# A change to a kernel

A Trainium2 kernel in raw Bass. Each change is traced through the code before it is run; then its result is given, and at the end why.

## The inputs

From the reference program:

~~~python
D_MODEL = 2048
BATCH = 1
SEQ = 256
DEPTH = 1
HEAD_DIM = 128
A_HEADS = 8
A_WIDTH = A_HEADS * HEAD_DIM
IDX_HEADS = 16
IDX_DIM = 64
TOPK_MAX = 256
B_HEADS = 4
B_WIDTH = B_HEADS * 2 * HEAD_DIM
Q_BLOCK = 128
ROPE_THETA = 10000.0
NORM_EPS = 1e-6
SUBLN_EPS = 1e-5
SPLIT_SIZES = (
    A_WIDTH, A_WIDTH, A_WIDTH, A_WIDTH,
    IDX_HEADS * IDX_DIM, IDX_DIM, IDX_HEADS,
    B_WIDTH, B_WIDTH, B_WIDTH, B_WIDTH,
    D_MODEL, D_MODEL,
)
IN_COLS = sum(SPLIT_SIZES)
kernel_name = 'hybrid_dsa_diffattn_gated_merge'
_drawn_inputs = setup_inputs
def setup_inputs(seed: int = 0) -> dict:
    key = jax.random.key(seed)
    ks = jax.random.split(key, 16)
    f32 = jnp.float32
    x = jax.random.normal(ks[0], (BATCH, SEQ, D_MODEL), f32)
    positions = jnp.broadcast_to(jnp.arange(SEQ, dtype=jnp.int32), (BATCH, SEQ))
    norm_gain = 1.0 + 0.02 * jax.random.normal(ks[1], (DEPTH, D_MODEL), f32)
    w_in = jax.random.normal(ks[2], (DEPTH, D_MODEL, IN_COLS), f32) * D_MODEL ** -0.5
    a_q_gain = 1.0 + 0.02 * jax.random.normal(ks[3], (DEPTH, HEAD_DIM), f32)
    a_k_gain = 1.0 + 0.02 * jax.random.normal(ks[4], (DEPTH, HEAD_DIM), f32)
    b_q_gain = 1.0 + 0.02 * jax.random.normal(ks[5], (DEPTH, HEAD_DIM), f32)
    b_k_gain = 1.0 + 0.02 * jax.random.normal(ks[6], (DEPTH, HEAD_DIM), f32)
    lambda_q1 = 0.1 * jax.random.normal(ks[7], (DEPTH, HEAD_DIM), f32)
    lambda_k1 = 0.1 * jax.random.normal(ks[8], (DEPTH, HEAD_DIM), f32)
    lambda_q2 = 0.1 * jax.random.normal(ks[9], (DEPTH, HEAD_DIM), f32)
    lambda_k2 = 0.1 * jax.random.normal(ks[10], (DEPTH, HEAD_DIM), f32)
    b_subln_gain = 1.0 + 0.02 * jax.random.normal(ks[11], (DEPTH, 2 * HEAD_DIM), f32)
    w_o_a = jax.random.normal(ks[12], (DEPTH, A_WIDTH, D_MODEL), f32) * A_WIDTH ** -0.5
    w_o_b = jax.random.normal(ks[13], (DEPTH, B_WIDTH, D_MODEL), f32) * B_WIDTH ** -0.5
    w_out = jax.random.normal(ks[14], (DEPTH, D_MODEL, D_MODEL), f32) * D_MODEL ** -0.5
    return {'x': x, 'positions': positions, 'norm_gain': norm_gain, 'w_in': w_in,
            'a_q_gain': a_q_gain, 'a_k_gain': a_k_gain, 'b_q_gain': b_q_gain, 'b_k_gain': b_k_gain,
            'lambda_q1': lambda_q1, 'lambda_k1': lambda_k1, 'lambda_q2': lambda_q2, 'lambda_k2': lambda_k2,
            'b_subln_gain': b_subln_gain, 'w_o_a': w_o_a, 'w_o_b': w_o_b, 'w_out': w_out}
def setup_inputs(seed=0):
    import zlib
    import numpy as np
    out = dict(_drawn_inputs(seed))
    spreads = {}
    factors = {'norm_gain': 4.18,
     'a_q_gain': 8.0,
     'a_k_gain': 8.0,
     'b_q_gain': 8.0,
     'b_k_gain': 8.0,
     'lambda_k1': 57.728,
     'lambda_q2': 7.039,
     'lambda_k2': 4.773,
     'b_subln_gain': 27.199,
     'lambda_q1': 8.0}
    for name, (base, spread) in spreads.items():
        noise = np.random.default_rng([zlib.crc32(name.encode()), seed]).standard_normal(out[name].shape)
        drawn = base * np.exp(spread * noise) if base else spread * noise
        out[name] = __import__('jax').numpy.asarray(drawn.astype(out[name].dtype))
    for name, factor in factors.items():
        out[name] = (out[name] * factor).astype(out[name].dtype)
    return out
~~~

## The kernel

This version passes the check below. Parts that the changes do not touch are left out, as marked.

~~~python
from contextlib import ExitStack
import concourse.bass as bass
from concourse import mybir
from concourse.alu_op_type import AluOpType as ALU
ACT = mybir.ActivationFunctionType
F32 = mybir.dt.float32
F32R = mybir.dt.float32r
I32 = mybir.dt.int32
P = 128
D = 2048
S = 256
RT = S // P
KT = D // P
HD = 128
IDX_HEADS, IDX_DIM = 16, 64
TOPK = S // 4
A_HEADS, B_HEADS = 8, 4
NORM_EPS, SUBLN_EPS = 1e-6, 1e-5
LAMBDA_INIT = 0.2
SCALE = HD ** -0.5
IDX_SCALE = IDX_HEADS ** -0.5 * IDX_DIM ** -0.5
CW = 512
CK = 8
RING = 4
KIWI = IDX_DIM + IDX_HEADS
A_W = A_HEADS * HD
COL = {}
# ... lines 28 to 30 left out
    COL[_name] = _at
    _at += _width
IN_COLS = _at
C_QI, C_QK, C_V, C_G, C_M = 0, 2, 10, 14, 18
C_O = 26
U_O = C_O * CK
U_W = U_O + 8 * 4
U_END = U_W + 4 * CK
C_INDEX = 11
U_TOPK = 15 * CK
U_A = 16 * CK
U_B = U_A + 4 * A_HEADS
U_OGT = U_B + 8 * B_HEADS
U_KIWI = 16
NEG = -1.0e30
MARK = -3.0e38
# ... lines 47 to 49 left out
ROUND = 12582912.0
PI_BELOW = 3.1415925
HALF_PI = 1.5707963267948966
def build_layer(nc, x, positions, inv_freq, norm_gain, w_in, a_q_gain, a_k_gain, b_q_gain, b_k_gain,
# ... lines 54 to 56 left out
    with ExitStack() as ctx:
        place = [-(-nc.sbuf_base // 64) * 64]
        def sb(name, shape, dt=F32, at=None):
            size = 4
            for n in shape[1:]:
                size *= n
            offset = place[0] if at is None else at
            if at is None:
                place[0] += -(-size // 64) * 64
                assert place[0] <= nc.sbuf_usable_end, (name, place[0])
            return nc.alloc_sbuf_tensor_at(name, shape, dt, offset=offset)
        def sem(name):
            return ctx.enter_context(nc.semaphore(name))
# ... lines 70 to 75 left out
        qkT = sb("qkT", [P, 5 * 8, S])
        ogT_hi = sb("ogT_hi", [P, KT, S], F32R, at=qk_at)
        ogT_lo = sb("ogT_lo", [P, KT, S], F32R, at=qk_at + 4 * KT * S)
        QI, QA, KA, QB, KB = 0, 8, 16, 24, 32
# ... lines 80 to 83 left out
        xr = m[:, 0, :].rearrange("p (r d) -> p r d", r=RT)
# ... lines 85 to 91 left out
        QB_COLS = 3 * P
# ... lines 93 to 104 left out
        sub_gain = sb("sub_gain", [P, 2 * HD])
# ... lines 106 to 108 left out
        pos_i = sb("pos_i", [P, RT], I32)
        pos_f = sb("pos_f", [P, RT])
        half = sb("half", [P, 8])
        small = sb("small", [P, 96])
        ss_x, ms_x, rstd = small[:, 0:2], small[:, 2:4], small[:, 4:6]
        ss_h, ms_h, r_h = small[:, 8:16], small[:, 16:24], small[:, 24:32]
        lam_s, lam_e, neg_lam = small[:, 32:34], small[:, 34:36], small[:, 36:37]
        max_s, neg_max, sum_p = small[:, 40:44], small[:, 44:48], small[:, 48:52]
        inv_p, mix = small[:, 52:56], small[:, 56:58]
        ss_o, ms_o, r_o, f_o = small[:, 60:62], small[:, 62:64], small[:, 64:66], small[:, 66:68]
        v0 = v[:, 0, :]
        gains = v0[:, 0:512].rearrange("p (i d) -> p i d", i=4)
        lams = v0[:, 512:1024].rearrange("p (i d) -> p i d", i=4)
        lam_prod = v0[:, 1024:1280].rearrange("p (i d) -> p i d", i=2)
        v1 = v[:, 1, :]
        freq = v1[:, 0:64]
        def phases(n):
            return v1[:, 64 + 128 * n:192 + 128 * n]
        ang, turns, red1, red2, red3, red4, absr, sin_t, cos_t, nsin_t = (phases(n) for n in range(10))
        kst = v1[:, 1408:1568].rearrange("p (r n) -> p r n", r=RT)
        k_cos = v1[:, 1568:1696].rearrange("p (r n) -> p r n", r=RT)
# ... lines 130 to 135 left out
        ps = ctx.enter_context(nc.psum_tensor("ps", [P, 8, CW], F32))
        T0, S0 = 4, 6
        x_landed = [sem(f"x_landed_{i}") for i in range(4)]
        consts_landed = sem("consts_landed")
        gain_landed = sem("gain_landed")
        kiwi_landed = sem("kiwi_landed")
        raw_landed = [sem(f"raw_landed_{i}") for i in range(RING)]
        res_landed = sem("res_landed")
        out_landed = sem("out_landed")
        ident_ready = sem("ident_ready")
        causal_ready = sem("causal_ready")
        pool_wrote = sem("pool_wrote")
        hi_ready, lo_ready, unit_done = sem("hi_ready"), sem("lo_ready"), sem("unit_done")
        kiwi_hi_ready, kiwi_lo_ready, kiwi_done = sem("kiwi_hi_ready"), sem("kiwi_lo_ready"), sem("kiwi_done")
        chunk_out, tail_out = sem("chunk_out"), sem("tail_out")
        split_T, split_hi, split_lo = sem("split_T"), sem("split_hi"), sem("split_lo")
        gainT_psum, gainT_ready = sem("gainT_psum"), sem("gainT_ready")
        reduced, sin_ready, tables_ready = sem("reduced"), sem("sin_ready"), sem("tables_ready")
        lam_sums, lam_exps = sem("lam_sums"), sem("lam_exps")
        x_squares, rstd_ready = sem("x_squares"), sem("rstd_ready")
        h_squares, r_h_ready, rope_done = sem("h_squares"), sem("r_h_ready"), sem("rope_done")
        qk_transposed, qkT_ready = sem("qk_transposed"), sem("qkT_ready")
        kiwi_out, ki_roped, ki_transposed, kiT_ready = (sem("kiwi_out"), sem("ki_roped"),
                                                        sem("ki_transposed"), sem("kiT_ready"))
        idx_scores, idx_relu, idx_added = sem("idx_scores"), sem("idx_relu"), sem("idx_added")
        scores, neg_max_ready, probs_ready = sem("scores"), sem("neg_max_ready"), sem("probs_ready")
        probsT_psum, probsT_ready, heads_psum, og_ready = (sem("probsT_psum"), sem("probsT_ready"),
                                                           sem("heads_psum"), sem("og_ready"))
        mixed = sem("mixed")
        o_squares, r_o_ready = sem("o_squares"), sem("r_o_ready")
        gates_ready = sem("gates_ready")
# ... lines 167 to 170 left out
        def _(sp):
            def load_x(j):
                sp.dma_start(xr[:, :, j * CW:(j + 1) * CW],
                             x_rows[:, :, j * CW:(j + 1) * CW]).then_inc(x_landed[j], 16)
            def load(slot, u, weights, k0, col):
                if not isinstance(u, int) or u >= RING:
                    sp.wait_ge(lo_ready, u - (RING - 1))
                src = weights[0][k0 * P:(k0 + 2) * P, bass.ds(col, CW)].rearrange("(k p) n -> p k n", p=P)
                sp.dma_start(raw[:, slot], src).then_inc(raw_landed[slot], 16)
            def load_chunk(c, col):
                for i in range(CK):
                    load(i % RING, c * CK + i, w_in, 2 * i, col)
            for i in range(CK):
                if i % 2 == 0 and i < 4:
                    load_x(i // 2)
                if i == 4:
                    load_x(2)
                    load_x(3)
                load(i % RING, i, w_in, 2 * i, COL["qi"])
            for n in range(1, 2):
                load_chunk(C_QI + n, COL["qi"] + n * CW)
                if n == 1:
                    sp.dma_start(kiwi_raw, w_in[0][:, COL["kiwi"]:COL["kiwi"] + KIWI]
                                 .rearrange("(k p) n -> p k n", p=P)).then_inc(kiwi_landed, 16)
            with sp.Fori(0, 2) as branch:
                with sp.Fori(0, 4) as n:
                    load_chunk(C_QK + branch * 4 + n, branch * COL["qb"] + n * CW)
            for c, name in ((C_V, "va"), (C_V + 2, "vb"), (C_G, "ga"), (C_G + 2, "gb")):
                with sp.Fori(0, 2) as n:
                    load_chunk(n + c, n * CW + COL[name])
            with sp.Fori(0, 8) as n:
                load_chunk(n + C_M, n * CW + COL["ma"])
            for n in range(4):
                for b, weights in enumerate((w_o_a, w_o_b)):
                    for i in range(4):
                        load(i, U_O + 8 * n + 4 * b + i, weights, 2 * i, n * CW)
                if n == 0:
                    sp.wait_ge(split_lo, 16)
                    sp.dma_start(g[:, :, :], x_rows).then_inc(res_landed, 16)
            for n in range(4):
                for i in range(CK):
                    load(i % RING, U_W + CK * n + i, w_out, 2 * i, n * CW)
            for n in range(4):
                sp.wait_ge(tail_out, 8 + n + 1)
                sp.dma_start(out_rows[:, :, n * CW:(n + 1) * CW],
                             g[:, :, n * CW:(n + 1) * CW]).then_inc(out_landed, 16)
            sp.wait_ge(out_landed, 4 * 16)
        @block.gpsimd
        def _(pool):
            nc.gpsimd.memset(ident[:, :], 0.0).then_inc(pool_wrote, 1)
            nc.gpsimd.memset(bias_b[:, :], 0.0).then_inc(pool_wrote, 1)
            nc.gpsimd.memset(half[:, :], -0.5).then_inc(pool_wrote, 1)
            pool.wait_ge(pool_wrote, 3)
            nc.gpsimd.affine_select(out=ident[:, :], in_=ident[:, :], compare_op=ALU.not_equal, fill=1.0,
                                    base=0, pattern=[[-1, P]], channel_multiplier=1).then_inc(ident_ready, 1)
            for start in (0, 2 * P):
                blk = bias_b[:, start:start + P]
                last = nc.gpsimd.affine_select(out=blk, in_=blk, compare_op=ALU.is_ge, fill=NEG, base=0,
                                               pattern=[[-1, P]], channel_multiplier=1)
            last.then_inc(causal_ready, 1)
            wrote = [3]
            def root(out, mean, total, n, width, eps):
                nc.gpsimd.tensor_scalar(mean, total, 1.0 / n, eps, ALU.mult, ALU.add).then_inc(pool_wrote, 1)
                wrote[0] = wrote[0] + 1
                pool.wait_ge(pool_wrote, wrote[0])
                return nc.gpsimd.tensor_tensor(out, mean, half[:, 0:width], ALU.pow)
            pool.wait_ge(x_squares, 1)
            root(rstd, ms_x, ss_x, D, RT, NORM_EPS).then_inc(rstd_ready, 1)
            for n in range(8):
                pool.wait_ge(h_squares, n + 1)
                root(r_h, ms_h, ss_h, HD, 8, NORM_EPS).then_inc(r_h_ready, 1)
            for h in range(B_HEADS):
                pool.wait_ge(o_squares, h + 1)
                root(r_o, ms_o, ss_o, 2 * HD, RT, SUBLN_EPS).then_inc(r_o_ready, 1)
        @block.tensor
        def _(pe):
            mm = nc.tensor.matmul
            def unit(u, slot, k0, s_hi, s_lo, bank, first, last):
                pe.wait_ge(lo_ready, u + 1)
                for j in range(2):
                    for r in range(RT):
                        a_hi = s_hi[:, k0 + j, r * P:(r + 1) * P]
                        a_lo = s_lo[:, k0 + j, r * P:(r + 1) * P]
                        o = ps[:, bank + r, :]
                        mm(o, a_hi, hi[:, slot, j], start=first and j == 0, stop=False)
                        mm(o, a_hi, lo[:, slot, j], start=False, stop=False)
                        ins = mm(o, a_lo, hi[:, slot, j], start=False, stop=last and j == 1)
                ins.then_inc(unit_done, 1)
            def w_in_unit(c, i, parity):
                if isinstance(c, int) and c == 0:
                    pe.wait_ge(split_lo, i + 1)
                if i == 0 and (not isinstance(c, int) or c >= 2):
                    pe.wait_ge(chunk_out, c - 1)
                unit(c * CK + i, i % RING, 2 * i, hT_hi, hT_lo, 2 * parity, i == 0, i == CK - 1)
            def transpose_roped(n):
                pe.wait_ge(rope_done, n + 1)
                if not isinstance(n, int) or n > 0:
                    pe.wait_ge(qkT_ready, n)
                for b in range(4):
                    for r in range(RT):
                        o = ps[:, T0 + b // 2, (b % 2) * S + r * P:(b % 2) * S + (r + 1) * P]
                        ins = nc.tensor.transpose(o, roped[:, r, b * P:(b + 1) * P], ident[:, :])
                ins.then_inc(qk_transposed, 1)
            def transpose_step(rows, bank):
                for b in range(2):
                    for r in range(RT):
                        o = ps[:, bank, b * S + r * P:b * S + (r + 1) * P]
                        ins = nc.tensor.transpose(o, rows(b, r), ident[:, :])
                ins.then_inc(split_T, 1)
# ... lines 280 to 282 left out
            def transpose_x(n):
                if n % 2 == 0:
                    pe.wait_ge(x_landed[n // 2], 16)
                if n >= 4:
                    pe.wait_ge(split_lo, n - 3)
                transpose_step(lambda b, r: xr[:, r, (2 * n + b) * P:(2 * n + b + 1) * P], 4 + n % 4)
# ... lines 289 to 327 left out
            def index_scores(h):
                if h < 2:
                    pe.wait_ge(kiT_ready, 1)
                    pe.wait_ge(qkT_ready, 2)
                else:
                    pe.wait_ge(idx_relu, h - 1)
                a = (h % 2) * IDX_DIM
                q = qkT[a:a + IDX_DIM, QI + h // 2, :]
                k = kiT[a:a + IDX_DIM, :]
                o = ps[:, S0 + h % 2, :]
                mm(o[:, 0:P], q[:, 0:P], k[:, 0:P], start=True, stop=True)
                mm(o[:, P:P + S], q[:, P:S], k[:, :], start=True, stop=True).then_inc(idx_scores, 1)
            def qk_scores(q_block, k_block, bank):
                o = ps[:, bank, :]
                mm(o[:, 0:P], qkT[:, q_block, 0:P], qkT[:, k_block, 0:P], start=True, stop=True)
                mm(o[:, P:P + S], qkT[:, q_block, P:S], qkT[:, k_block, :],
                   start=True, stop=True).then_inc(scores, 1)
            def transpose_probs(src, head):
                for b in range(3):
                    ins = nc.tensor.transpose(ps[:, T0 + head % 2, b * P:(b + 1) * P],
                                              src[:, b * P:(b + 1) * P], ident[:, :])
                ins.then_inc(probsT_psum, 1)
            def weighted_values(pT, bank, col, width):
                o = ps[:, bank, :]
                mm(o[:, 0:width], pT[:, 0:P], v[:, 0, col:col + width], start=True, stop=True)
                mm(o[:, width:2 * width], pT[:, P:2 * P], v[:, 0, col:col + width], start=True, stop=False)
                mm(o[:, width:2 * width], pT[:, 2 * P:3 * P], v[:, 1, col:col + width],
                   start=False, stop=True).then_inc(heads_psum, 1)
            for c in range(10, C_O):
                for i in range(CK):
# ... lines 358 to 377 left out
                    if U_B <= u < U_OGT:
# ... lines 379 to 386 left out
                        if step == 5:
                            pe.wait_ge(probsT_ready, A_HEADS + h + 1)
                            weighted_values(probsT[h % 2], S0, A_W + 2 * h * HD, 2 * HD)
                    if u >= U_OGT and i % 2 == 0:
                        n = (u - U_OGT) // 2
                        pe.wait_ge(og_ready, A_HEADS + B_HEADS)
# ... lines 393 to 396 left out
            def merged_step(t):
                if t % 2 == 0:
                    pe.wait_ge(merged, t // 2 + 1)
                pe.wait_ge(split_lo, 16 + t - 1)
                transpose_step(lambda b, r: stage[:, r, (2 * (t % 2) + b) * P:(2 * (t % 2) + b + 1) * P],
                               T0 + t % 2)
            for n in range(4):
                for branch in range(2):
                    for i in range(4):
                        u = U_O + 8 * n + 4 * branch + i
                        if n > 0 and branch == 0 and i >= 2:
                            merged_step(2 * (n - 1) + i - 2)
                        if i == 0:
                            if n == 0:
                                pe.wait_ge(chunk_out, C_O - 1 + branch)
                            else:
                                pe.wait_ge(tail_out, 2 * n - 1 + branch)
                        if n == 0 and i == 0:
                            pe.wait_ge(split_lo, 8 + 4 * (branch + 1))
                        unit(u, i, 8 * branch + 2 * i, ogT_hi, ogT_lo, 2 * branch, i == 0, i == 3)
            for n in range(4):
                for i in range(CK):
                    if n == 0 and i in (2, 3):
                        merged_step(6 + i - 2)
                    if i == 0:
                        pe.wait_ge(tail_out, 6 + n + 1)
                    if n == 0 and i in (0, 6, 7):
                        pe.wait_ge(split_lo, {0: 22, 6: 23, 7: 24}[i])
                    unit(U_W + CK * n + i, i % RING, 2 * i, hT_hi, hT_lo, 2 * (n % 2), i == 0, i == CK - 1)
        @block.scalar
        def _(act):
            activation = nc.scalar.activation
            act.dma_start(gain_rows[:, :], norm_gain[0].rearrange("(k p) -> k p", p=P)).then_inc(gain_landed, 16)
            act.dma_start(pos_i[:, :], positions[0].rearrange("(r p) -> p r", p=P),
                          allow_slow_non_contiguous=True).then_inc(consts_landed, 16)
            act.dma_start(freq, inv_freq[0].partition_broadcast(P)).then_inc(consts_landed, 16)
            for i, row in enumerate((a_q_gain, a_k_gain, b_q_gain, b_k_gain)):
                act.dma_start(gains[:, i], row[0].partition_broadcast(P)).then_inc(consts_landed, 16)
            for i, row in enumerate((lambda_q1, lambda_k1, lambda_q2, lambda_k2)):
                act.dma_start(lams[:, i], row[0].partition_broadcast(P)).then_inc(consts_landed, 16)
            act.dma_start(sub_gain[:, :], b_subln_gain[0].partition_broadcast(P)).then_inc(consts_landed, 16)
            def split_hi_step(t, dst, k0, bank):
                act.wait_ge(split_T, t + 1)
                activation(dst[:, bass.ds(k0, 2), :], ps[:, bank, :].rearrange("p (k s) -> p k s", k=2),
                           ACT.Copy).then_inc(split_hi, 1)
            act.wait_ge(gainT_psum, 1)
            activation(gainT[:, :], ps[:, 0, 0:KT], ACT.Copy).then_inc(gainT_ready, 1)
            act.wait_ge(gainT_ready, 1)
            def x_hi(t):
                act.wait_ge(split_T, t + 1)
                for b in range(2):
                    k = 2 * t + b
                    ins = activation(hT_hi[:, k, :], ps[:, 4 + t % 4, b * S:(b + 1) * S], ACT.Copy,
                                     scale=gainT[:, k:k + 1])
                ins.then_inc(split_hi, 1)
            def make_hi(u, slot, turn):
                act.wait_ge(raw_landed[slot], turn * 16 + 16)
                if not isinstance(u, int) or u >= RING:
                    act.wait_ge(unit_done, u - (RING - 1))
                activation(hi[:, slot], raw[:, slot], ACT.Copy).then_inc(hi_ready, 1)
            def make_hi_ahead(c, i):
                make_hi(c * CK + (i + RING), i % RING, c * 2 + (i // RING + 1))
            def chunk_to(c, dst, func=ACT.Copy):
                parity = c[1] if isinstance(c, tuple) else c % 2
                c = c[0] if isinstance(c, tuple) else c
                act.wait_ge(unit_done, c * CK + CK)
                for r in range(RT):
                    ins = activation(dst(r), ps[:, 2 * parity + r, :], func, scale=rstd[:, r:r + 1])
                ins.then_inc(chunk_out, 1)
            def qk_chunk(n, parity, norm, first=False):
                if not first:
                    act.wait_ge(rope_done, n)
                chunk_to((n, parity), lambda r: stage[:, r, :])
                if norm:
                    act.wait_ge(chunk_out, n + 1)
                    for r in range(RT):
                        for h in range(4):
                            at = slice(h * HD, (h + 1) * HD)
                            j = 4 * r + h
                            ins = activation(swapped[:, r, at], stage[:, r, at], ACT.Square,
                                             accum_out=ss_h[:, j:j + 1])
                    ins.then_inc(h_squares, 1)
            def qkT_out(n):
                act.wait_ge(qk_transposed, n + 1)
                activation(qkT[:, bass.ds(n * 4, 4), :],
                           ps[:, T0:T0 + 2, :].rearrange("p a (b s) -> p (a b) s", b=2),
                           ACT.Copy).then_inc(qkT_ready, 1)
            for u in range(CK):
                if u % 2 == 0:
                    x_hi(u)
                    x_hi(u + 1)
                make_hi(u, u % RING, u // RING)
            for r in range(RT):
                junk = qkT[:, 8 * r:8 * r + 8, :].rearrange("p a b -> p (a b)")
                ins = activation(junk, xr[:, r, :], ACT.Square, accum_out=ss_x[:, r:r + 1])
            ins.then_inc(x_squares, 1)
            act.wait_ge(reduced, 1)
            activation(sin_t, red4, ACT.Sin).then_inc(sin_ready, 1)
            activation(cos_t, absr, ACT.Sin, scale=-1.0, bias=HALF_PI).then_inc(sin_ready, 1)
            act.wait_ge(lam_sums, 1)
            activation(lam_e, lam_s, ACT.Exp).then_inc(lam_exps, 1)
            for i in range(4, CK):
                make_hi_ahead(0, i)
            for i in range(CK):
                if i == 0:
                    act.wait_ge(rstd_ready, 1)
                    qk_chunk(0, 0, norm=False, first=True)
                    act.wait_ge(kiwi_landed, 16)
                    activation(kiwi_hi[:, :, :], kiwi_raw, ACT.Copy).then_inc(kiwi_hi_ready, 1)
                if i == 7:
                    qkT_out(0)
                make_hi_ahead(1, i)
            for c in (2, 3):
                for i in range(CK):
                    if i == 0:
                        qk_chunk(c - 1, (c - 1) % 2, norm=c == 3)
                    if c == 2 and i == 1:
                        act.wait_ge(kiwi_done, 1)
                        for r in range(RT):
                            ins = activation(kst[:, r, :], ps[:, S0 + r, 0:KIWI], ACT.Copy, scale=rstd[:, r:r + 1])
                        ins.then_inc(kiwi_out, 1)
                    if c == 3 and i == 1:
                        act.wait_ge(ki_transposed, 1)
                        activation(kiT[:, :], ps[:, S0, 0:S], ACT.Copy).then_inc(kiT_ready, 1)
# ... lines 521 to 523 left out
            with act.Fori(0, 3) as pair:
                for parity in range(2):
                    c = pair * 2 + (4 + parity)
                    for i in range(CK):
                        if i == 0:
                            qk_chunk(c - 1, 1 - parity, norm=True)
                        if i == 7:
                            qkT_out(c - 1)
                        make_hi_ahead(c, i)
            def exps(tile, buf, n):
                act.wait_ge(neg_max_ready, tile + 1)
                for t, at in enumerate((slice(0, P), slice(P, QB_COLS))):
                    j = 2 * n + t
                    ins = activation(probs[buf][:, at], masked[buf][:, at], ACT.Exp, scale=SCALE,
                                     bias=neg_max[:, j:j + 1], accum_out=sum_p[:, j:j + 1])
                ins.then_inc(probs_ready, 1)
            def probsT_out(head, buf):
                act.wait_ge(probsT_psum, head + 1)
                activation(probsT[buf], ps[:, T0 + buf, 0:QB_COLS], ACT.Copy).then_inc(probsT_ready, 1)
            for c in range(10, C_O):
                for i in range(CK):
                    u = c * CK + i
                    if i == 0:
                        if c == 10:
                            qk_chunk(9, 1, norm=True)
                        elif c <= C_G:
                            at = (c - 1 - C_V) * CW
# ... lines 551 to 554 left out
                        else:
                            at = (c - 1 - C_M) * CW
                            chunk_to(c - 1, lambda r: m[:, r, at:at + CW],
                                     ACT.Sigmoid if c == C_O - 1 else ACT.Copy)
                    if c == 10 and i == 7:
                        qkT_out(9)
                    if C_INDEX <= c < C_INDEX + 4 and i % 2 == 0:
                        h = 4 * (c - C_INDEX) + i // 2
                        act.wait_ge(idx_scores, h + 1)
                        if h >= 2:
                            act.wait_ge(idx_added, h - 1)
                        else:
                            act.wait_ge(rope_done, 10)
                        activation(rel[h % 2], ps[:, S0 + h % 2, 0:QB_COLS], ACT.Relu).then_inc(idx_relu, 1)
                    if U_A <= u < U_B:
                        h, step = divmod(u - U_A, 4)
                        if step == 0:
                            exps(h, h % 2, h % 2)
                        if step == 2:
                            probsT_out(h, h % 2)
                    if U_B <= u < U_OGT:
                        h, step = divmod(u - U_B, 8)
                        if step == 0:
                            for n in range(2):
                                exps(A_HEADS + 2 * h + n, n, n)
                        if step == 4:
                            probsT_out(A_HEADS + h, h % 2)
                        if step == 5:
                            act.wait_ge(heads_psum, A_HEADS + h + 1)
                            for t in range(RT):
                                ins = activation(masked[t][:, 0:2 * HD], ps[:, S0, t * 2 * HD:(t + 1) * 2 * HD],
                                                 ACT.Square, scale=inv_p[:, t:t + 1], accum_out=ss_o[:, t:t + 1])
                            ins.then_inc(o_squares, 1)
                    if u >= U_OGT and i % 2 == 0:
                        n = (u - U_OGT) // 2
                        split_hi_step(8 + n, ogT_hi, 2 * n, T0 + n % 2)
                        if n >= 1 and n <= 6:
                            act.wait_ge(chunk_out, C_M + n)
                            part = m[:, :, (n - 1) * CW:n * CW]
                            activation(part, part, ACT.Sigmoid).then_inc(gates_ready, 1)
                    make_hi_ahead(c, i)
            def merged_hi(t):
                split_hi_step(16 + t, hT_hi, 2 * t, T0 + t % 2)
            for u in range(U_O, U_END):
                if u == U_O:
                    chunk_to(C_O - 1, lambda r: m[:, r, 7 * CW:8 * CW], ACT.Sigmoid)
                n, step = divmod(u - U_O, 8)
                if 1 <= n <= 4 and step in (2, 3):
                    merged_hi(2 * (n - 1) + step - 2)
                if u + RING < U_END:
                    make_hi(u + RING, u % RING, u // RING + 1)
        @block.vector
        def _(dve):
            tt, stt, ts = nc.vector.tensor_tensor, nc.vector.scalar_tensor_tensor, nc.vector.tensor_scalar
            wrote = [0]
            def mark(ins):
                ins.then_inc(dve_wrote, 1)
                wrote[0] = wrote[0] + 1
            def settle():
                dve.wait_ge(dve_wrote, wrote[0])
            def split_lo_step(t, dst, src_hi, k0, bank):
                dve.wait_ge(split_hi, t + 1)
                tt(dst[:, bass.ds(k0, 2), :], ps[:, bank, :].rearrange("p (k s) -> p k s", k=2),
                   src_hi[:, bass.ds(k0, 2), :].bitcast(F32), ALU.subtract).then_inc(split_lo, 1)
            def reduce_phases():
                dve.wait_ge(consts_landed, 11 * 16)
                mark(nc.vector.tensor_copy(pos_f[:, :], pos_i[:, :]))
                mark(tt(lam_prod[:, 0], lams[:, 0], lams[:, 1], ALU.mult))
                mark(tt(lam_prod[:, 1], lams[:, 2], lams[:, 3], ALU.mult))
                settle()
                for r in range(RT):
                    mark(ts(ang[:, r * 64:(r + 1) * 64], freq, pos_f[:, r:r + 1], None, ALU.mult))
                nc.vector.reduce_sum(lam_s, lam_prod, axis=mybir.AxisListType.X).then_inc(lam_sums, 1)
                settle()
                mark(ts(turns, ang, 1.0 / 6.283185307179586, ROUND, ALU.mult, ALU.add))
                settle()
                mark(ts(red1, turns, ROUND, None, ALU.subtract))
                settle()
                mark(stt(red2, red1, -TWO_PI_1, ang, ALU.mult, ALU.add))
                settle()
                mark(stt(red3, red1, -TWO_PI_2, red2, ALU.mult, ALU.add))
                settle()
                mark(stt(turns, red1, -TWO_PI_3, red3, ALU.mult, ALU.add))
                settle()
                mark(ts(red4, turns, PI_BELOW, -PI_BELOW, ALU.min, ALU.max))
                settle()
                stt(absr, red4, -1.0, red4, ALU.mult, ALU.max).then_inc(reduced, 1)
            def make_tables():
                dve.wait_ge(sin_ready, 2)
                mark(ts(nsin_t, sin_t, -1.0, None, ALU.mult))
                settle()
                half_shape = [P, 4, HD // 2]
                for r in range(RT):
                    c_r, s_r, ns_r = (t[:, r * 64:(r + 1) * 64] for t in (cos_t, sin_t, nsin_t))
                    for b in range(2):
                        half_b, other = slice(b * 64, b * 64 + 64), slice(64 - b * 64, 128 - b * 64)
                        mark(tt(tab_c[:, :, r, half_b], gains[:, :, half_b],
                                c_r.unsqueeze(1).to_broadcast(half_shape), ALU.mult))
                        mark(tt(tab_s[:, :, r, half_b], gains[:, :, other],
                                (ns_r if b == 0 else s_r).unsqueeze(1).to_broadcast(half_shape), ALU.mult))
                        mark(nc.vector.tensor_copy(tab_ci[:, r, b * 32:b * 32 + 32], c_r[:, 0:64:2]))
                        mark(nc.vector.tensor_copy(tab_si[:, r, b * 32:b * 32 + 32],
                                                   (ns_r if b == 0 else s_r)[:, 0:64:2]))
                mark(ts(sub_gain[:, :], sub_gain[:, :], 1.0 - LAMBDA_INIT, None, ALU.mult))
                dve.wait_ge(lam_exps, 1)
                mark(stt(neg_lam, lam_e[:, 1:2], -LAMBDA_INIT, lam_e[:, 0:1], ALU.add, ALU.subtract))
            def x_lo(t):
                dve.wait_ge(split_hi, t + 1)
                for b in range(2):
                    k = 2 * t + b
                    ins = stt(hT_lo[:, k, :], ps[:, 4 + t % 4, b * S:(b + 1) * S], gainT[:, k:k + 1],
                              hT_hi[:, k, :].bitcast(F32), ALU.mult, ALU.subtract)
                ins.then_inc(split_lo, 1)
            def make_lo(u, slot):
                dve.wait_ge(hi_ready, u + 1)
                tt(lo[:, slot], raw[:, slot], hi[:, slot].bitcast(F32), ALU.subtract).then_inc(lo_ready, 1)
            def make_lo_ahead(c, i):
                make_lo(c * CK + (i + RING), i % RING)
            def heads_view(t, r, hh, dd):
                return t[:, r, :].rearrange("p (h d) -> p h d", d=dd)
            def rope(n, width, cos_of, sin_of, step):
# ... lines 676 to 688 left out
                else:
                    settle()
                    tt(roped[:, :, :], roped[:, :, :], swapped[:, :, :], ALU.add).then_inc(rope_done, 1)
            def norm_rope(n, i_tab, step):
                if step == 0:
                    dve.wait_ge(r_h_ready, n - 1)
                    src = stage[:, :, :].rearrange("p r (h d) -> p (r h) d", d=HD)
                    mark(tt(src, src, r_h.unsqueeze(2).to_broadcast([P, 8, HD]), ALU.mult))
                elif step == 1:
                    settle()
                    rope(n, HD, lambda r: tab_c[:, bass.ds(i_tab, 1), r, :].squeeze(1),
                         lambda r: tab_s[:, bass.ds(i_tab, 1), r, :].squeeze(1), 0)
                else:
                    rope(n, HD, None, None, 1)
            def index_rope(n, step):
                if step == 0:
                    dve.wait_ge(chunk_out, n + 1)
                    settle()
                if step < 2:
                    rope(n, IDX_DIM, lambda r: tab_ci[:, r, :], lambda r: tab_si[:, r, :], step)
            for u in range(CK):
                if u % 2 == 0:
                    x_lo(u)
                    x_lo(u + 1)
                make_lo(u, u % RING)
            reduce_phases()
            for i in range(4, CK):
                make_lo_ahead(0, i)
                if i == 5:
                    make_tables()
            for i in range(CK):
                if i == 0:
                    dve.wait_ge(kiwi_hi_ready, 1)
                    tt(kiwi_lo[:, :, :], kiwi_raw, kiwi_hi[:, :, :].bitcast(F32), ALU.subtract).then_inc(kiwi_lo_ready, 1)
                if 1 <= i <= 2:
                    index_rope(0, i - 1)
                make_lo_ahead(1, i)
            for c in (2, 3):
                for i in range(CK):
                    if 1 <= i <= 3:
                        if c == 2:
                            index_rope(1, i - 1)
                        else:
                            norm_rope(2, 0, i - 1)
                    if c == 2 and i == 4:
                        dve.wait_ge(kiwi_out, 1)
                        mark(tt(k_cos, kst[:, :, 0:IDX_DIM], tab_ci, ALU.mult))
# ... lines 736 to 740 left out
                        for b in range(2):
                            ins = tt(kr[:, :, b * IDX_DIM:(b + 1) * IDX_DIM], k_cos, k_swap, ALU.add)
                        ins.then_inc(ki_roped, 1)
                    make_lo_ahead(c, i)
# ... lines 745 to 754 left out
            wrote[0] = before + 3 * for_each
            def masked_max(buf, bank, bias, n, tile):
                dve.wait_ge(scores, tile + 1)
                for t, at in enumerate((slice(0, P), slice(P, QB_COLS))):
                    j = 2 * n + t
                    mark(nc.vector.tensor_tensor_reduce(
                        out=masked[buf][:, at], in0=ps[:, bank, at], in1=bias[:, at], scale=1.0, scalar=MARK,
                        op0=ALU.add, op1=ALU.max, accum_out=max_s[:, j:j + 1]))
                settle()
                ts(neg_max[:, 2 * n:2 * n + 2], max_s[:, 2 * n:2 * n + 2], -SCALE, None,
                   ALU.mult).then_inc(neg_max_ready, 1)
            def topk_round():
                tiles = (slice(0, P), slice(P, QB_COLS))
                settle()
                for t, at in enumerate(tiles):
                    mark(nc.vector.max(top8[:, t], score[:, at]))
                settle()
                for t, at in enumerate(tiles):
                    mark(nc.vector.match_replace(score[:, at], top8[:, t], score[:, at], MARK))
            for c in range(10, C_O):
                for i in range(CK):
# ... lines 776 to 778 left out
                    if C_INDEX <= c < C_INDEX + 4 and i % 2 == 0:
# ... lines 780 to 784 left out
                        for t, at in enumerate((slice(0, P), slice(P, QB_COLS))):
                            ins = stt(score[:, at], rel[h % 2][:, at], w_idx[:, t, h:h + 1],
                                      (bias_b if h == 0 else score)[:, at], ALU.mult, ALU.add)
                            if t == 0:
                                mark(ins)
# ... lines 790 to 793 left out
                    if u == U_A - 1:
                        settle()
                        mark(ts(bias_a[:, :], score[:, :], 0.5 * MARK, NEG, ALU.is_gt, ALU.mult))
                        settle()
                        mark(tt(bias_a[:, :], bias_a[:, :], bias_b[:, :], ALU.add))
                        settle()
                    if U_A <= u < U_B:
                        h, step = divmod(u - U_A, 4)
                        n = h % 2
                        if step == 0:
                            masked_max(n, S0 + n, bias_a, n, h)
                        if step == 3:
                            dve.wait_ge(probs_ready, h + 1)
                            mark(nc.vector.reciprocal(inv_p[:, 2 * n:2 * n + 2], sum_p[:, 2 * n:2 * n + 2]))
                            dve.wait_ge(heads_psum, h + 1)
                            dve.wait_ge(chunk_out, C_G + 2)
                            settle()
                            for t in range(RT):
                                part = g[:, t, h * HD:(h + 1) * HD]
                                ins = stt(part, ps[:, S0 + n, t * HD:(t + 1) * HD], inv_p[:, 2 * n + t:2 * n + t + 1],
                                          part, ALU.mult, ALU.mult)
                            ins.then_inc(og_ready, 1)
                    if c == C_M and i in (1, 2):
                        r = i - 1
                        if r == 0:
                            dve.wait_ge(chunk_out, C_M)
                        part = g[:, r, A_W:2 * A_W].rearrange("p (h d) -> p h d", d=2 * HD)
                        mark(tt(part, part, sub_gain[:, :].unsqueeze(1).to_broadcast([P, B_HEADS, 2 * HD]), ALU.mult))
                    if U_B <= u < U_OGT:
                        h, step = divmod(u - U_B, 8)
                        if step == 0:
                            for n in range(2):
                                masked_max(n, S0 + n, bias_b, n, A_HEADS + 2 * h + n)
                        if step == 2:
                            dve.wait_ge(probs_ready, A_HEADS + 2 * h + 2)
                            mark(nc.vector.reciprocal(inv_p, sum_p))
                            settle()
                            mark(stt(mix, sum_p[:, 0:2], neg_lam, inv_p[:, 2:4], ALU.mult, ALU.mult))
                            settle()
                            for t, at in enumerate((slice(0, P), slice(P, QB_COLS))):
                                ins = stt(probs[0][:, at], probs[1][:, at], mix[:, t:t + 1], probs[0][:, at],
                                          ALU.mult, ALU.add)
                            ins.then_inc(mixed, 1)
                        if step == 6:
                            dve.wait_ge(r_o_ready, h + 1)
                            mark(tt(f_o, r_o, inv_p[:, 0:2], ALU.mult))
                            settle()
                            for t in range(RT):
                                at = A_W + h * 2 * HD
                                part = g[:, t, at:at + 2 * HD]
                                ins = stt(part, ps[:, S0, t * 2 * HD:(t + 1) * 2 * HD], f_o[:, t:t + 1], part,
                                          ALU.mult, ALU.mult)
                            ins.then_inc(og_ready, 1)
                    if u >= U_OGT and i % 2 == 0:
                        n = (u - U_OGT) // 2
                        split_lo_step(8 + n, ogT_lo, ogT_hi, 2 * n, T0 + n % 2)
                    make_lo_ahead(c, i)
            def add_residual(u, n):
                dve.wait_ge(unit_done, u)
                if n == 0:
                    dve.wait_ge(res_landed, 16)
                part = g[:, :, n * CW:(n + 1) * CW]
                bank = 2 * (n % 2)
                tt(part, ps[:, bank:bank + 2, :], part, ALU.add).then_inc(tail_out, 1)
            for u in range(U_O, U_END):
                n, step = divmod(u - U_O, 8)
                if n < 4 and step == 4:
                    if n == 0:
                        dve.wait_ge(gates_ready, 6)
# ... lines 863 to 865 left out
                    tt(part, ps[:, 0:2, :], part, ALU.mult).then_inc(tail_out, 1)
                if 1 <= n <= 4 and step == 0:
                    dve.wait_ge(unit_done, u)
                    a_part, b_part = (m[:, :, b * D + (n - 1) * CW:b * D + n * CW] for b in range(2))
                    tt(b_part, ps[:, 2:4, :], b_part, ALU.mult).then_inc(tail_out, 1)
                    dve.wait_ge(tail_out, 2 * n)
                    if n >= 2:
                        dve.wait_ge(split_T, 16 + 2 * (n - 1))
                    tt(stage[:, :, :], a_part, b_part, ALU.add).then_inc(merged, 1)
                if 1 <= n <= 4 and step in (2, 3):
                    t = 2 * (n - 1) + step - 2
# ... lines 877 to 882 left out
_INS = ["x", "positions", "inv_freq", "norm_gain", "w_in", "a_q_gain", "a_k_gain", "b_q_gain", "b_k_gain",
        "lambda_q1", "lambda_k1", "lambda_q2", "lambda_k2", "b_subln_gain", "w_o_a", "w_o_b", "w_out"]
def kernel(**inputs):
# ... lines 886 to 893 left out
    for name in _INS:
        a = freqs if name == "inv_freq" else _np.ascontiguousarray(inputs[name])
        arrays[f"in_{name}"] = a
        args.append(nc.dram_tensor(f"in_{name}", a.shape, _mybir.dt.from_np(a.dtype), kind="ExternalInput").ap())
    args.append(nc.dram_tensor("out_0", (1, S, D), _mybir.dt.from_np(_np.dtype("float32")),
# ... lines 899 to 902 left out
~~~

## The check

Each version is built for the chip and then run in the instruction-level simulator with its race detector on. The run must end, and the outputs must be finite and agree with the reference within bounds. A version can fail by a data race, a semaphore race, a deadlock, NaN or inf, wrong values, a read of memory that it has not written, or a refusal by the build. The simulator fills memory that was never written with NaN and refuses most reads of bytes that still belong to an earlier tile.

## Change 1, to the kernel above

~~~diff
--- before.py
+++ after.py
@@ -150,8 +150,8 @@
         chunk_out, tail_out = sem("chunk_out"), sem("tail_out")
         split_T, split_hi, split_lo = sem("split_T"), sem("split_hi"), sem("split_lo")
         gainT_psum, gainT_ready = sem("gainT_psum"), sem("gainT_ready")
-        reduced, sin_ready, tables_ready = sem("reduced"), sem("sin_ready"), sem("tables_ready")
-        lam_sums, lam_exps = sem("lam_sums"), sem("lam_exps")
+        reduced, sin_ready = sem("reduced"), sem("sin_ready")
+        lam_exps = sem("lam_exps")
         x_squares, rstd_ready = sem("x_squares"), sem("rstd_ready")
         h_squares, r_h_ready, rope_done = sem("h_squares"), sem("r_h_ready"), sem("rope_done")
         qk_transposed, qkT_ready = sem("qk_transposed"), sem("qkT_ready")
@@ -181,17 +181,25 @@
                 for i in range(CK):
                     load(i % RING, c * CK + i, w_in, 2 * i, col)
             for i in range(CK):
-                if i % 2 == 0 and i < 4:
+                if i in (0, 2):
                     load_x(i // 2)
                 if i == 4:
                     load_x(2)
                     load_x(3)
+                    sp.dma_start(pos_i[:, :], positions[0].rearrange("(r p) -> p r", p=P),
+                                  allow_slow_non_contiguous=True).then_inc(consts_landed, 16)
+                    sp.dma_start(freq, inv_freq[0].partition_broadcast(P)).then_inc(consts_landed, 16)
+                    for i, row in enumerate((a_q_gain, a_k_gain, b_q_gain, b_k_gain)):
+                        sp.dma_start(gains[:, i], row[0].partition_broadcast(P)).then_inc(consts_landed, 16)
+                    for i, row in enumerate((lambda_q1, lambda_k1, lambda_q2, lambda_k2)):
+                        sp.dma_start(lams[:, i], row[0].partition_broadcast(P)).then_inc(consts_landed, 16)
+                    sp.dma_start(sub_gain[:, :], b_subln_gain[0].partition_broadcast(P)).then_inc(consts_landed, 16)
                 load(i % RING, i, w_in, 2 * i, COL["qi"])
-            for n in range(1, 2):
-                load_chunk(C_QI + n, COL["qi"] + n * CW)
-                if n == 1:
+            for i in range(CK):
+                if i == 2:
                     sp.dma_start(kiwi_raw, w_in[0][:, COL["kiwi"]:COL["kiwi"] + KIWI]
                                  .rearrange("(k p) n -> p k n", p=P)).then_inc(kiwi_landed, 16)
+                load(i % RING, CK + i, w_in, 2 * i, COL["qi"] + CW)
             with sp.Fori(0, 2) as branch:
                 with sp.Fori(0, 4) as n:
                     load_chunk(C_QK + branch * 4 + n, branch * COL["qb"] + n * CW)
@@ -427,14 +435,6 @@
         def _(act):
             activation = nc.scalar.activation
             act.dma_start(gain_rows[:, :], norm_gain[0].rearrange("(k p) -> k p", p=P)).then_inc(gain_landed, 16)
-            act.dma_start(pos_i[:, :], positions[0].rearrange("(r p) -> p r", p=P),
-                          allow_slow_non_contiguous=True).then_inc(consts_landed, 16)
-            act.dma_start(freq, inv_freq[0].partition_broadcast(P)).then_inc(consts_landed, 16)
-            for i, row in enumerate((a_q_gain, a_k_gain, b_q_gain, b_k_gain)):
-                act.dma_start(gains[:, i], row[0].partition_broadcast(P)).then_inc(consts_landed, 16)
-            for i, row in enumerate((lambda_q1, lambda_k1, lambda_q2, lambda_k2)):
-                act.dma_start(lams[:, i], row[0].partition_broadcast(P)).then_inc(consts_landed, 16)
-            act.dma_start(sub_gain[:, :], b_subln_gain[0].partition_broadcast(P)).then_inc(consts_landed, 16)
             def split_hi_step(t, dst, k0, bank):
                 act.wait_ge(split_T, t + 1)
                 activation(dst[:, bass.ds(k0, 2), :], ps[:, bank, :].rearrange("p (k s) -> p k s", k=2),
@@ -486,21 +486,23 @@
                     x_hi(u)
                     x_hi(u + 1)
                 make_hi(u, u % RING, u // RING)
-            for r in range(RT):
-                junk = qkT[:, 8 * r:8 * r + 8, :].rearrange("p a b -> p (a b)")
-                ins = activation(junk, xr[:, r, :], ACT.Square, accum_out=ss_x[:, r:r + 1])
-            ins.then_inc(x_squares, 1)
-            act.wait_ge(reduced, 1)
-            activation(sin_t, red4, ACT.Sin).then_inc(sin_ready, 1)
-            activation(cos_t, absr, ACT.Sin, scale=-1.0, bias=HALF_PI).then_inc(sin_ready, 1)
-            act.wait_ge(lam_sums, 1)
-            activation(lam_e, lam_s, ACT.Exp).then_inc(lam_exps, 1)
             for i in range(4, CK):
+                if i < 6:
+                    r = i - 4
+                    junk = qkT[:, 8 * r:8 * r + 8, :].rearrange("p a b -> p (a b)")
+                    ins = activation(junk, xr[:, r, :], ACT.Square, accum_out=ss_x[:, r:r + 1])
+                    if r == RT - 1:
+                        ins.then_inc(x_squares, 1)
+                if i == 6:
+                    act.wait_ge(reduced, 1)
+                    activation(sin_t, red4, ACT.Sin).then_inc(sin_ready, 1)
+                    activation(cos_t, absr, ACT.Sin, scale=-1.0, bias=HALF_PI).then_inc(sin_ready, 1)
                 make_hi_ahead(0, i)
             for i in range(CK):
                 if i == 0:
                     act.wait_ge(rstd_ready, 1)
                     qk_chunk(0, 0, norm=False, first=True)
+                if i == 6:
                     act.wait_ge(kiwi_landed, 16)
                     activation(kiwi_hi[:, :, :], kiwi_raw, ACT.Copy).then_inc(kiwi_hi_ready, 1)
                 if i == 7:
@@ -574,6 +576,8 @@
                             probsT_out(h, h % 2)
                     if U_B <= u < U_OGT:
                         h, step = divmod(u - U_B, 8)
+                        if u == U_B:
+                            activation(lam_e, lam_s, ACT.Exp).then_inc(lam_exps, 1)
                         if step == 0:
                             for n in range(2):
                                 exps(A_HEADS + 2 * h + n, n, n)
@@ -624,7 +628,7 @@
                 settle()
                 for r in range(RT):
                     mark(ts(ang[:, r * 64:(r + 1) * 64], freq, pos_f[:, r:r + 1], None, ALU.mult))
-                nc.vector.reduce_sum(lam_s, lam_prod, axis=mybir.AxisListType.X).then_inc(lam_sums, 1)
+                mark(nc.vector.reduce_sum(lam_s, lam_prod, axis=mybir.AxisListType.X))
                 settle()
                 mark(ts(turns, ang, 1.0 / 6.283185307179586, ROUND, ALU.mult, ALU.add))
                 settle()
@@ -656,8 +660,6 @@
                         mark(nc.vector.tensor_copy(tab_si[:, r, b * 32:b * 32 + 32],
                                                    (ns_r if b == 0 else s_r)[:, 0:64:2]))
                 mark(ts(sub_gain[:, :], sub_gain[:, :], 1.0 - LAMBDA_INIT, None, ALU.mult))
-                dve.wait_ge(lam_exps, 1)
-                mark(stt(neg_lam, lam_e[:, 1:2], -LAMBDA_INIT, lam_e[:, 0:1], ALU.add, ALU.subtract))
             def x_lo(t):
                 dve.wait_ge(split_hi, t + 1)
                 for b in range(2):
@@ -711,13 +713,14 @@
                     x_lo(u)
                     x_lo(u + 1)
                 make_lo(u, u % RING)
-            reduce_phases()
             for i in range(4, CK):
+                if i == 5:
+                    reduce_phases()
+                if i == 7:
+                    make_tables()
                 make_lo_ahead(0, i)
-                if i == 5:
-                    make_tables()
             for i in range(CK):
-                if i == 0:
+                if i == 6:
                     dve.wait_ge(kiwi_hi_ready, 1)
                     tt(kiwi_lo[:, :, :], kiwi_raw, kiwi_hi[:, :, :].bitcast(F32), ALU.subtract).then_inc(kiwi_lo_ready, 1)
                 if 1 <= i <= 2:
@@ -827,6 +830,10 @@
                         if step == 2:
                             dve.wait_ge(probs_ready, A_HEADS + 2 * h + 2)
                             mark(nc.vector.reciprocal(inv_p, sum_p))
+                            if h == 0:
+                                dve.wait_ge(lam_exps, 1)
+                                mark(stt(neg_lam, lam_e[:, 1:2], -LAMBDA_INIT, lam_e[:, 0:1],
+                                         ALU.add, ALU.subtract))
                             settle()
                             mark(stt(mix, sum_p[:, 0:2], neg_lam, inv_p[:, 2:4], ALU.mult, ALU.mult))
                             settle()
~~~

### Trace

1. Hunks in order.
 - Semaphores: `tables_ready` and `lam_sums` are dropped.
 - SP: the eleven constant loads (`pos_i`, `freq`, `gains`, `lams`, `sub_gain`, on `consts_landed`) move here, before load 4. The `kiwi_raw` load moves from after load 15 to before load 10.
 - ACT start: the same eleven loads are removed.
 - ACT: the squares of `xr` move to i = 4, 5 and the Sins to i = 6. The Exp of `lam_s` leaves for `u == U_B`. `kiwi_hi` moves from i = 0 to i = 6 of chunk 1.
 - DVE: `reduce_sum` becomes a mark. `neg_lam` moves to step 2 of h = 0. `reduce_phases` moves to i = 5, `make_tables` to i = 7 and `kiwi_lo` to i = 6.

2. Do dropped names still have users? The printed text has no other `tables_ready`. `lam_sums` had one increment and one wait, and both are removed. The `x_squares`, `reduced` and `sin_ready` names survive.

3. Constant count: `pos_i` 1, `freq` 1, gains 4, lams 4, `sub_gain` 1 makes 11, and `dve.wait_ge(consts_landed, 11 * 16)` asks for 176. All eleven must complete, so no partial mix can meet the wait. The Trainium skill's DMA page says completion is not FIFO per issuing engine; waiting for the full total does not need FIFO. SP reaches these loads after loads 0 to 3, which have no `lo_ready` wait, and before load 4 waits for `lo_ready` 1. SP is therefore not blocked on DVE here. The closures use `pos_i`, `freq` and the others from the enclosing scope, so the names resolve on SP. These are plain copies without a cast, legal on that queue.

4. Are the destinations free at the later time? `gains` and `lams` are v0 columns 0 to 1023, and `freq` is v1 columns 0 to 63. Values from the `va` chunk reach `v` only after chunk 10. No printed earlier access touches those columns.

5. ACT/DVE order around the first ring, i = 4 to 7.
 - ACT i = 4: square r = 0, then hi 8, which waits `unit_done` 5.
 - ACT i = 5: square r = 1 with `x_squares`, then hi 9.
 - ACT i = 6: wait `reduced` 1, two Sins, then hi 10.
 - ACT i = 7: hi 11.
 - DVE i = 4: lo 8, needs `hi_ready` 9.
 - DVE i = 5: `reduce_phases`, then lo 9, needs `hi_ready` 10.
 - DVE i = 6: lo 10. i = 7: `make_tables` waits `sin_ready` 2, then lo 11.
 Does ACT at i = 6 wait on something behind lo 10? `reduced` comes from the DVE's i = 5, which needs only hi 8, lo 8 and the constants. PE can finish units 5 and 6 from los already made. No cycle forms.

6. Square split: the increment is on r = 1 only, with a Copy (hi 8) between the squares. Does Pool see `ss_x[:, 0]`? ScalarE's queue is strict FIFO by the Trainium skill's TensorE page, and r = 0 is two engine instructions earlier on that queue. The pair was already published by the last one's completion. `junk` occupies `qkT` blocks 0 to 15. The next printed writer is `qkT_out(0)` at chunk 1, i = 7, on the same engine and behind `rstd_ready`. `xr` remains intact unless something else overlays it; the kiwi step takes that up.

7. Rope tables: `index_rope(0, 0)` runs on DVE at chunk 1, i = 1, after `make_tables` on the same engine. Its step 0 calls `settle()`, which covers every table mark. Moving the tables to i = 7 leaves them ahead of the first reader.

8. `lam_s`: the ACT Exp now has no direct wait. Which line orders it? `mark(nc.vector.reduce_sum(lam_s, ...))` is followed by `settle()`, so the DVE waits for that completion before `turns`. `absr` comes later and increments `reduced`; ACT waited for `reduced` 1 at i = 6, well before U_B. That chain closes the read. `lam_s` is `small` 32:34, `lam_e` 34:36, `neg_lam` 36:37. Other slices begin at 40 or end at 32, so the values survive to U_B.

9. Mark count: `make_tables` loses one mark and `reduce_phases` gains one. `wrote[0]` is the same on entering chunk 1, so the dynamic loop's base is unaffected even though its lines are partly left out. At step 2 of h = 0 one more mark is added, in unrolled code, and later settles count it.

10. ACT issues the Exp at U_B = 16·8 + 32 = 160, before the first `exps` of the B heads. DVE at u = 162 waits `lam_exps` 1 and writes `neg_lam`. `settle()` precedes `mix`. ACT's Exp depends on nothing after 160, so the wait terminates. The first and only reader printed is `mix`.

11. Kiwi load: load 9 waits `lo_ready` 6, so the DMA may start when lo 5 is complete, instead of `lo_ready` 12. Does it overwrite live bytes? The definition of `kiwi_raw` is left out. If it overlaid `xr`, the squares at i = 4, 5 would be unprotected; if it overlaid `roped` or `swapped`, `index_rope(0)` at i = 1, 2 would now come before the late `kiwi_lo`. The printed lines show neither overlay. They show that `xr` is only `m[:, 0, :]`. This stays an unseen risk.

12. Kiwi order for deadlock: ACT reaches i = 6 after hi 17, which waits `unit_done` 14, so units 0 to 13 must finish. DVE makes `kiwi_lo` after lo 17. PE consumes kiwi in lines left out. A PE wait on `kiwi_lo_ready` ahead of unit 13 would close a cycle; one placed after unit 13 would not. The first printed consumer is ACT's `kiwi_done` wait at chunk 2, i = 1, after hi 20, which needs `unit_done` 17. That allows a late PE position. SP sends the kiwi load before load 10, so `kiwi_landed` 16 arrives without needing ACT at i = 6.

13. `kiwi_hi` at i = 6 precedes `qkT_out(0)` at i = 7, and the latter waits `qk_transposed` 1. That follows `rope_done` 1 from DVE i = 2. DVE at i = 6 needs only `kiwi_hi_ready`, which ACT supplies at its own i = 6 before hi 18. The two engines do not cross.

14. Weighing: every printed chain closes. The riskiest new read is `lam_s` without `lam_sums`, closed by the `settle()` after `reduce_sum` together with `act.wait_ge(reduced, 1)`. The remaining doubts are the unseen kiwi consumer on PE (a hang) and the unseen kiwi placement (a race). The forecast is a pass.

Verdict before the run: it passes the check (chance of passing: 77 in 100).

### Result

The version failed with a data race.

~~~text
RaceCondition: Single-core race (core 0)
WRITE(raw_49) without proper synchronization with prior op WRITE(raw_49) that updates raw_landed_3 to 16, but this WRITE only waited on raw_landed_3 >= 0. Both are SDMA packets (numbered per (queue, engine) ring, over the whole run, in the order their producers registered them): prior is packets on HWDGE queue of SP (qSPDynamicHW) engines 0,1,2,3,4,5,6,7,8,9,10,11,12,13,14,15 (#5 on engine 0); current is packets on HWDGE queue of SP (qSPDynamicHW) engines 0,1,2,3,4,5,6,7,8,9,10,11,12,13,14,15 (#19 on engine 0): same ring (engine 0), but no packet from #5 up to (not including) #19 carries DMB o [cut]
Prior Instruction I-87 :  SP DMACopy out=[dt.float32@raw_49_set+3072:[[4096, 128], [512, 2], [1, 512]]] in=[dt.float32@in_w_in_set+10289152:[[13392, 128], [1714176, 2], [1, 512]]] queue=qSPDynamicHW mode=Copy oob_is_err=True cce_op=AluOpType.bypass single_packet=False ant_dge_precooked=True  update:S[raw_landed_3]+=16
Current Instruction I-101 :  SP DMACopy out=[dt.float32@raw_49_set+3072:[[4096, 128], [512, 2], [1, 512]]] in=[dt.float32@in_w_in_set+10289152:[[13392, 128], [1714176, 2], [1, 512]]] queue=qSPDynamicHW mode=Copy oob_is_err=True cce_op=AluOpType.bypass single_packet=False ant_dge_precooked=True  update:S[raw_landed_3]+=16
~~~

## Trying a fix

The message reports two SP writes to `raw` slot 3 (`raw_49_set+3072`), I-87 and I-101, the second waiting only for `raw_landed_3 >= 0`; its end is cut. Both read source offset 10289152 = 768 * 13392 + 4096: rows from k0 = 6, column `COL["qi"]`. So both are load 3. From I-87, two `load_x` DMAs and eleven constant loads lead to I-101, where load 4 belongs. Change 1 put `for i, row in enumerate(...)` for `gains` and `lams` inside `for i in range(CK)`. They leave `i` at 3, so the `load` below them repeats unit 3: `u >= RING` is false, no `lo_ready` wait is made, and unit 4 is never loaded. A repair must keep the outer `i` at 4. Renaming both inner variables does this and keeps the constants on SP. No other printed place in the change rebinds its loop's `i`.

~~~diff
--- before.py
+++ after.py
@@ -190,8 +190,8 @@
                                   allow_slow_non_contiguous=True).then_inc(consts_landed, 16)
                     sp.dma_start(freq, inv_freq[0].partition_broadcast(P)).then_inc(consts_landed, 16)
-                    for i, row in enumerate((a_q_gain, a_k_gain, b_q_gain, b_k_gain)):
-                        sp.dma_start(gains[:, i], row[0].partition_broadcast(P)).then_inc(consts_landed, 16)
-                    for i, row in enumerate((lambda_q1, lambda_k1, lambda_q2, lambda_k2)):
-                        sp.dma_start(lams[:, i], row[0].partition_broadcast(P)).then_inc(consts_landed, 16)
+                    for j, row in enumerate((a_q_gain, a_k_gain, b_q_gain, b_k_gain)):
+                        sp.dma_start(gains[:, j], row[0].partition_broadcast(P)).then_inc(consts_landed, 16)
+                    for j, row in enumerate((lambda_q1, lambda_k1, lambda_q2, lambda_k2)):
+                        sp.dma_start(lams[:, j], row[0].partition_broadcast(P)).then_inc(consts_landed, 16)
                     sp.dma_start(sub_gain[:, :], b_subln_gain[0].partition_broadcast(P)).then_inc(consts_landed, 16)
                 load(i % RING, i, w_in, 2 * i, COL["qi"])
~~~

With `j` inside, `i` stays 4, so the load goes to slot 0 as unit 4 after `lo_ready` 1, and `raw_landed[3]` counts loads 3 and 7 as before. The constants still total 176, and no wait or buffer changes. The rename brings no risk of its own. What the early stop may have hidden is the earlier kiwi load, whose buffer is not printed, and the later `kiwi_lo` against the left-out PE consumer. A pass is likelier than not. Chance of passing: 77 in 100.

The patched version passed the check.

The pass confirms the cause. Behind the race no further fault showed, so the early `kiwi_raw` load and the late `kiwi_lo` hold in this check; the doubts about them were guesses at left-out lines. The patched version was not run on a chip. The rename cures the fault and adds no wait that the change did not intend. It gives up no part of the change, and the printed code shows no second place to mend.

## Why change 1 failed

The rule is Python's: a `for` nested in another rebinds a shared name, and the statements after it see the last value. It is read from the code. Before the change the enumerates stood at the start of the ACT body, outside any loop over `i`. The Trainium skill's DMA page adds that two DMAs on one queue are not ordered by it, so the repeated write to slot 3 had nothing to order it.

A chip would be harmed (not run). Unit 4 is never loaded: `make_hi(4, 0, 1)` waits for `raw_landed[0]` 32, which only load 8 could supply, and load 8 waits for `lo_ready` 5, which needs that `make_hi`. The code alone shows this hang behind the race.

The trace in hindsight. Step 3 went wrong. It said SP reaches the constants "before load 4 waits for `lo_ready` 1", taking for granted that load 4 still follows. It counted the eleven DMAs and checked that names resolve, but did not carry the value of `i` through the branch to the trailing `load(i % RING, i, ...)`. The rebinding is printed in the diff, and the guard in `load` is printed in the kernel. Step 1 made the same slip when it placed the constants "before load 4".

Step 5 inherited the error: its hi 8 and `unit_done` 5 are never reached, since hi 4 waits for ever. Its claim that no cycle forms is false for this version, as is step 14's that every printed chain closes. Three later steps rest on the same assumption. Step 12 says that `kiwi_landed` 16 arrives, but the kiwi load is issued after loads 8 and 9, and SP stops at load 8. Step 13 says that ACT supplies `kiwi_hi_ready` at its own i = 6 of chunk 1, but ACT stops at hi 4. Step 10 says that the `lam_exps` wait terminates, but neither engine gets that far. The kiwi doubts of steps 11 and 12 are not what failed; the patched version keeps those moves and passes.

To carry over. When a block containing its own `for` loops is moved inside another unrolled Python loop, compare the loop variables and evaluate the statements after the block with the values the inner loops leave, including any guard such as `u >= RING` that decides whether a wait is emitted.
